# A change to a kernel

A Trainium2 kernel in raw Bass. Each change is traced through the code before it is run; then its result is given, and at the end why.

## The inputs

From the reference program:

~~~python
D_MODEL = 1024
BATCH = 1
SEQ = 512
DEPTH = 2
DEC_BATCH = 8
DEC_SEQ = 1
PAST_LEN = 256
PAGE_SIZE = 128
HEAD_DIM = 64
D_PLE = 256
A_HEADS = 8
A_BRANCHES = ((128, 1), (512, 4), (2048, 16))
A_WIN_MAX = max(w for w, _ in A_BRANCHES)
B_HEADS = 4
B_DK = 64
B_DV = 128
B_GATE_RANK = 16
B_GATE_TAU = 16.0
B_CHUNK = 64
C_HEADS = 16
C_KV_HEADS = 4
C_IDX_HEADS = 8
C_IDX_DIM = 64
C_TOPK_MAX = 256
D_FF = ((8 * D_MODEL + 3 * 256 - 1) // (3 * 256)) * 256
N_BUCKETS = 32
REL_MAX_DIST = A_WIN_MAX
BIAS_HEADS = max(A_HEADS, C_HEADS)
Q_BLOCK = 128
NORM_EPS = 1e-6
N_AB = (DEPTH + 1) // 2
N_C = DEPTH // 2
AB_SPLITS = (A_HEADS * HEAD_DIM, A_HEADS * HEAD_DIM, A_HEADS * HEAD_DIM,
             B_HEADS * B_DK, B_HEADS * B_DK, B_HEADS * B_DV, B_GATE_RANK, B_HEADS * B_DV)
C_SPLITS = (C_HEADS * HEAD_DIM, C_KV_HEADS * HEAD_DIM, C_KV_HEADS * HEAD_DIM,
            C_IDX_HEADS * C_IDX_DIM, C_IDX_DIM, C_IDX_HEADS)
~~~

The reference program's inputs, by name, type and shape:

~~~text
x_prompt: float32 [1, 512, 1024]
x_sample: float32 [8, 1, 1024]
cache_a_k: float32 [1, 8, 256, 8, 64]
cache_a_v: float32 [1, 8, 256, 8, 64]
state_b: float32 [1, 8, 4, 64, 128]
cache_c_k: float32 [1, 20, 128, 4, 64]
cache_c_v: float32 [1, 20, 128, 4, 64]
cache_c_ik: float32 [1, 20, 128, 64]
page_table: int32 [8, 2]
p_prompt: float32 [2, 1, 512, 256]
p_sample: float32 [2, 8, 1, 256]
rel_bias: float32 [32, 16]
g_mix: float32 [2, 1024]
w_in_ab: float32 [1, 1024, 3088]
a_q_norm: float32 [1, 64]
a_k_norm: float32 [1, 64]
b_gate_w2: float32 [1, 16, 256]
b_gate_b: float32 [1, 256]
b_out_norm: float32 [1, 128]
w_out_ab: float32 [1, 1024, 1024]
w_in_c: float32 [1, 1024, 2120]
c_q_norm: float32 [1, 64]
c_k_norm: float32 [1, 64]
c_ik_norm: float32 [1, 64]
w_out_c: float32 [1, 1024, 1024]
g_ffn: float32 [2, 1024]
w_ff1: float32 [2, 1024, 2816]
w_ff3: float32 [2, 1024, 2816]
w_ff2: float32 [2, 2816, 1024]
g_ple: float32 [2, 1024]
w_ple_gate: float32 [2, 1024, 1024]
w_ple_proj: float32 [2, 256, 1024]
~~~

## The kernel

This version passes the check below. Parts that the changes do not touch are left out, as marked.

~~~python
import math
from contextlib import ExitStack
import numpy as np
import concourse.bass as bass
from concourse import mybir
from concourse.alu_op_type import AluOpType as ALU
F32 = mybir.dt.float32
F32R = mybir.dt.float32r
I32 = mybir.dt.int32
ACT = mybir.ActivationFunctionType
AX = mybir.AxisListType
P = 128
DM, KC = 1024, 8
SEQ, NS = 512, 8
NT = SEQ + NS
HALF = NT // 2
DFF, FC = 2816, 22
DPLE = 256
HD = 64
# ... lines 20 to 26 left out
GC = 64
NCH = SEQ // GC
TOPK_P, TOPK_S = 128, 64
RW = 640
# ... lines 31 to 45 stand in the diff
W_UP0 = W_OUT0 + KC
W_DN0 = W_UP0 + 2 * FC
W_PR0 = W_DN0 + 3 * KC
W_G0 = W_PR0 + 2
W_C = W_G0 + KC
W_OUT1 = W_C + C_BLOCKS
W_UP1 = W_OUT1 + KC
W_DN1 = W_UP1 + 2 * FC
W_PR1 = W_DN1 + 3 * KC
W_G1 = W_PR1 + 2
Y_BQ, Y_BK, Y_BV, Y_V, Y_BG, Y_Q, Y_K = 0, 2, 4, 8, 12, 16, 20
# ... lines 57 to 66 left out
def build(nc, a):
    ctx = ExitStack()
    def sb(name, shape, dt=F32, scope=None):
        return (scope or ctx).enter_context(nc.sbuf_tensor(name, shape, dt))
    sems = {}
    def S(name):
        if name not in sems:
            sems[name] = ctx.enter_context(nc.semaphore(name))
        return sems[name]
    with ctx:
        x = sb("x", [P, KC, NT])
        act_hi = sb("act_hi", [P, KC, NT], F32R)
        act_lo = sb("act_lo", [P, KC, NT], F32R)
        w_raw = sb("w_raw", [P, 2, DM])
        w_hi = sb("w_hi", [P, 2, DM], F32R)
        w_lo = sb("w_lo", [P, 2, DM], F32R)
# ... lines 83 to 91 left out
        colsel = sb("colsel", [NS, P])
        sqsum = sb("sqsum", [P, NT])
# ... lines 94 to 99 stand in the diff
        nrs = sb("nrs", [P, NT])
        pt = (tmp[:, 0, 0:SEQ], tmp[:, 1, 0:SEQ], rs[:, 0, 0:SEQ], rs[:, 1, 0:SEQ])
# ... lines 102 to 213 left out
        owC = sb("owC", [P, 8, NS], scope=sC)
        sc8 = sb("sc8", [NS, NK], scope=sC)
# ... lines 216 to 221 stand in the diff
        v_sum = sb("v_sum", [P, 7, DM // 2], scope=sV)
        sV.close()
# ... lines 224 to 226 left out
        xn = sb("xn", [P, KC, NT], scope=sN)
# ... lines 228 to 230 left out
        p_raw = sb("p_raw", [P, 2, NT], scope=sP)
        p_hi = sb("p_hi", [P, 2, NT], F32R, scope=sP)
        p_lo = sb("p_lo", [P, 2, NT], F32R, scope=sP)
        t1_sum = sb("t1_sum", [P, 4, HALF], scope=sP)
# ... lines 235 to 243 stand in the diff
            return t[:, 4 * k:4 * k + 4, HALF * half:HALF * half + HALF]
        B11 = (act_quarter(act_hi, 0, 0), act_quarter(act_lo, 0, 0))
        T1 = (act_quarter(act_hi, 0, 1), act_quarter(act_lo, 0, 1))
        B21 = (act_quarter(act_hi, 1, 0), act_quarter(act_lo, 1, 0))
        B22 = (act_quarter(act_hi, 1, 1), act_quarter(act_lo, 1, 1))
# ... lines 249 to 294 stand in the diff
                UP_POOL += [("low", V_A12, f + 1)]
                UP_DVE += [("sum", V_S4, f + 1), ("low", V_S2, f + 1)]
            UP_ACT += [("e", f, 0), ("e", f, 1), ("e", f, 2)]
# ... lines 298 to 303 left out
        def count_of(order, l, *key):
            return len(order) * l + order.index(key) + 1
        def done(name, l, f):
            return count_of(UP_ORDER, l, name, f)
        def v_low_wait(eng, l, k, f):
            if k in MAIN:
                eng.wait_ge(S("up_pool"), count_of(UP_POOL, l, "low", k, f))
# ... lines 311 to 319 left out
        PS = ctx.enter_context(nc.psum_tensor("PS", [P, 8, 512], F32))
        def sample_out_a(r):
            return PS[HD * r:HD * r + HD, 6, 256:320].rearrange("p (t r b) -> p t r b", t=4, r=2)[:, :, r]
        def halves(t):
            return t.rearrange("p (h n) -> p h n", h=2)
        def slot(s):
            return PS[:, 2 * s:2 * s + 2, 0:HALF]
# ... lines 327 to 340 left out
        zeros_of = fresh.unsqueeze(1).to_broadcast([P, 2, SEQ])
        def three(t, third):
# ... lines 343 to 354 stand in the diff
            dict(b0=B_C, y=yC, n=C_BLOCKS, shift=0, normed=((4, 5, 8), (6, 8, 9), (10, 18, 11)),
                 order=tuple((n,) for n in range(C_BLOCKS)), y_rs=17),
# ... lines 357 to 378 left out
        def head_bias(queue, p, par, dst, h):
            src = bass.AP(tensor=a["rows"].tensor, offset=2 * h * RW + P - 1,
# ... lines 381 to 386 left out
        def _(sp):
# ... lines 388 to 404 left out
            def weights(b0, b1, place=0):
                def one(b, s):
                    sp.wait_ge(S("w_lo"), b - 1)
                    sp.dma_start(w_raw[:, s, :], a["w"][b + place if place else b]).then_inc(S(f"w_raw{s}"), 16)
                n = (b1 - b0) // 2
                if n:
                    with sp.Fori(0, n) as j:
                        for u in range(2):
                            one(j * 2 + (b0 + u), (b0 + u) % 2)
# ... lines 414 to 424 stand in the diff
                        v_low_wait(sp, who, V_A12, g)
                    else:
                        v_low_wait(sp, who, V_A22, g)
                sp.dma_start(v_raw[:, N % 3, :], a["w"][LAYERS[l]["w_up"] + n]).then_inc(S(f"v_raw{N % 3}"), 16)
            def down_weights(l, d):
                L = LAYERS[l]
                b, g = L["down"] + d, min(d // 4, 5)
                c0, n = GROUPS[g]
                many = 2 if g < 5 else 4
                m0 = many * (d - 4 * g)
                b0 = L["w_down"] + 3 * m0 + c0 // 8
                cols = slice(c0 % 8 * P, (c0 % 8 + n) * P)
                src = a["w"][b0:b0 + 3 * (many - 1) + 1:3, :, cols].rearrange("m p c -> p m c")
                sp.wait_ge(S("w_lo"), b - 1)
                sp.dma_start(w_raw[:, b % 2, :].rearrange("p (m c) -> p m c", m=many),
# ... lines 440 to 460 stand in the diff
                for d in range(FC - 2, DN):
                    down_weights(l, d)
                weights(L["gate"], L["gate"] + KC, L["w_gate"] - L["gate"])
# ... lines 464 to 557 left out
        def _(pool):
# ... lines 559 to 564 left out
            def low(b, s):
                pool.wait_ge(S("w_hi"), b + 1)
                in_halves(w_lo[:, s, :], w_raw[:, s, :], w_hi[:, s, :].bitcast(F32),
                          ALU.subtract).then_inc(S("w_lo"), 1)
            def blocks(b0, n):
                with pool.Fori(0, n - 1, 2) as j:
                    for u in range(2):
                        low(j + (b0 + u + 2), (b0 + u) % 2)
# ... lines 573 to 614 left out
                finish(last, last)
            def last_low(l):
# ... lines 617 to 624 stand in the diff
                                   ALU.subtract).then_inc(S("up_pool"), 1)
            def ffn(l):
                L = LAYERS[l]
# ... lines 628 to 641 stand in the diff
                pool.wait_ge(S("w_lo"), L["down"] + DN)
                if l == 0:
                    blocks(L["down"] + DN - 2, KC)
                    low(B_C, B_C % 2)
                    pool.wait_ge(S("w_lo"), B_C + 2)
# ... lines 647 to 651 left out
            other = (slice(HD, P), slice(0, HD))
# ... lines 653 to 664 left out
            def split_q(pair, par):
                hi, twin, lo, t = place_a(pair, par)
# ... lines 667 to 738 left out
        def _(pe):
# ... lines 740 to 776 left out
            def act_chunk(k):
                def wait(c):
                    pe.wait_ge(S("n_lo"), NORMED[k] + c + 1)
                return wait
# ... lines 781 to 870 left out
            def ffn(l):
                L = LAYERS[l]
                f0 = FREE_V * l + 1
                def out_block(j, u, **by):
                    pe.wait_ge(S("free_v"), j + (f0 + u))
                    block_products(j + (L["out"] + u), (L["out"] + u) % 2, u, by.get("chunks", EVERY), act_hi, act_lo,
                                   arrived=by.get("arrived"), step=by.get("step"))
# ... lines 878 to 894 left out
                for o in range(KC):
                    b = L["proj"] + o // 4
                    if o >= 2:
                        pe.wait_ge(S("up_act"), count_of(UP_ACT, l, "pp", o - 2))
                    block_products(b if o % 4 == 0 else None, b % 2, o % 2,
                                   [(o % 4 * 2 + c, c) for c in range(2)], p_hi, p_lo,
                                   inc="w_used" if o % 4 == 3 else "part")
                    if o == 2:
                        norm_sum(3 * l + 1)
# ... lines 904 to 910 stand in the diff
                    elif name == "P3":
# ... lines 912 to 927 stand in the diff
                                           start=fresh_bank and j == 0 and i == 0, stop=j == 3 and i == 2,
                                           skip_group_check=True)
                    mm.then_inc(S("u_p"), 1)
                def down(g, m):
# ... lines 932 to 934 left out
                    pe.wait_ge(S("w_lo"), b + 1)
                    pe.wait_ge(S("up_dve"), count_of(UP_DVE, l, "h_low", c0 + n - 1))
                    pe.wait_ge(S("free_v"), f0 + 8 + KC * g + m)
                    for half in range(2):
                        cols = slice(HALF * half, HALF * half + HALF)
                        for c in range(n):
                            j = m % (2 if g < 5 else 4) * n + c
                            place = (c0 + c) % KC
                            for i, (w, r) in enumerate(((w_hi, h_hi), (w_hi, h_lo), (w_lo, h_hi))):
                                mm = pe.matmul(PS[:, 4 + 2 * at + half, 0:HALF], w[:, b % 2, j * P:(j + 1) * P],
# ... lines 945 to 964 stand in the diff
                    down(4, m)
                for m in range(KC):
                    down(5, m)
# ... lines 968 to 979 left out
            def by_chunk(b, s, place, order, signals=0, arrived=None):
                pe.wait_ge(S("w_lo"), b + 1)
                for k, c in enumerate(order):
                    if arrived is not None:
                        arrived(c)
                    for half in range(2):
                        cols = slice(HALF * half, HALF * half + HALF)
# ... lines 987 to 1335 left out
        def _(act):
# ... lines 1337 to 1347 left out
            def high(b, s, slot_used=True):
                act.wait_ge(S(f"w_raw{s}"), b * 8 + (16 - 8 * s))
                if slot_used:
                    act.wait_ge(S("w_used"), b - 1)
                act.activation(w_hi[:, s, :], w_raw[:, s, :], ACT.Copy).then_inc(S("w_hi"), 1)
# ... lines 1353 to 1444 left out
            def ffn(l):
                L = LAYERS[l]
                v0 = FREE_V * l + 2
                for m in range(KC):
                    high(L["out"] + m + 2, (L["out"] + m) % 2)
                    if m == 0:
                        act.dma_start(p_raw[:], a["pT"][l]).then_inc(S("p_in"), 16)
                    if m == 3:
                        act.wait_ge(S("p_in"), 16 * (l + 1))
                        act.activation(p_hi[:], p_raw[:], ACT.Copy).then_inc(S("p_hi"), 1)
# ... lines 1455 to 1459 left out
                def project(o):
                    if o % 4 == 3:
                        act.wait_ge(S("w_used"), L["proj"] + o // 4 + 1)
# ... lines 1463 to 1484 stand in the diff
                        src = v_raw[:, N % 3, at:at + DM // 2]
                    else:
                        act.wait_ge(S("up_dve"), count_of(UP_DVE, l, "sum", k, f))
# ... lines 1488 to 1502 stand in the diff
                    act.activation(sqsum[:, HALF * (f % 2):HALF * (f % 2) + HALF], PS[:, BZ, 0:HALF],
# ... lines 1504 to 1550 stand in the diff
                        up_high(f + 1, V_S1)
                    gate_first(f)
# ... lines 1553 to 1560 stand in the diff
                high(L["down"] + DN - 3, (L["down"] + DN - 3) % 2)
                h_high(FC - 1)
                for b in range(L["down"] + DN - 2, L["down"] + DN):
# ... lines 1564 to 1869 left out
        def _(dve):
# ... lines 1871 to 1884 left out
            def low(k, c):
                g = (V_MIX, V_FFN, V_PLE)[k % 3] + KC * (k // 3) + c
                dve.wait_ge(S("n_hi"), NORMED[k] + c + 1)
                dve.scalar_tensor_tensor(act_lo[:, c, :], x[:, c, :], vecs[:, g:g + 1], act_hi[:, c, :].bitcast(F32),
                                         ALU.mult, ALU.subtract).then_inc(S("n_lo"), 1)
# ... lines 1890 to 1893 left out
            def attention(pairs, base, xs, ps, stat, bias, between=None):
# ... lines 1895 to 1904 left out
                def scale(i):
# ... lines 1906 to 1925 left out
            def ffn(l):
                L = LAYERS[l]
                clear_sum()
                for m in range(KC):
                    dve.wait_ge(S("w_used"), L["out"] + m + 1)
                    dve.tensor_tensor(halves(x[:, m, :]), slot(m % 2), halves(x[:, m, :]),
                                      ALU.add).then_inc(S("free_v"), 1)
                    if m < KC - 1:
# ... lines 1934 to 1942 stand in the diff
                    a11, a12 = v_raw[:, first_raw % 3, 0:half], v_raw[:, first_raw % 3, half:DM]
                    a21, a22 = v_raw[:, second_raw % 3, 0:half], v_raw[:, second_raw % 3, half:DM]
# ... lines 1945 to 1948 left out
                    elif k == V_S2:
                        dve.wait_ge(S("up_dve"), count_of(UP_DVE, l, "sum", V_S1, f))
                        t, u, op = v_sum[:, V_S1, :], a11, ALU.subtract
                    elif k == V_S4:
                        dve.wait_ge(S("up_dve"), count_of(UP_DVE, l, "sum", V_S2, f))
# ... lines 1954 to 1956 left out
                    dve.tensor_tensor(v_sum[:, k, :], t, u, op).then_inc(S("up_dve"), 1)
                def up_low(f, k):
                    if k == V_S1:
                        dve.wait_ge(S("up_dve"), count_of(UP_DVE, l, "sum", V_S2, f))
                    elif k == V_S2:
                        dve.wait_ge(S("up_dve"), count_of(UP_DVE, l, "sum", V_S4, f))
                    dve.wait_ge(S("up_act"), count_of(UP_ACT, l, "high", k, f))
                    dve.tensor_tensor(v_lo[:, k, :], v_sum[:, k, :], v_hi[:, k, :].bitcast(F32),
                                      ALU.subtract).then_inc(S("up_dve"), 1)
                def normalized(c):
                    g = V_FFN + KC * l + c
                    ins = dve.scalar_tensor_tensor(xn[:, c, :], x[:, c, :], vecs[:, g:g + 1], nrs[:], ALU.mult, ALU.mult)
                    ins.then_inc(S("up_dve"), 1)
                def moving_sum(i, c):
                    b11, b12 = xn[:, c:c + 2, first], xn[:, c:c + 2, second]
                    b21, b22 = xn[:, 4 + c:6 + c, first], xn[:, 4 + c:6 + c, second]
                    t = [s[:, c:c + 2, :] for s in t_sum]
                    if i == 1:
                        dve.wait_ge(S("up_dve"), count_of(UP_DVE, l, "xn", c + 1))
                        args = b12, b11
                    elif i == 2:
                        dve.wait_ge(S("up_dve"), count_of(UP_DVE, l, "xn", 4 + c + 1))
                        args = b22, t[0]
                    elif i == 3:
                        args = b22, b12
                    else:
# ... lines 1983 to 1998 stand in the diff
                def combine(after, f, out, t, bank):
                    dve.wait_ge(S("u_p"), done(after, l, f))
                    dve.tensor_tensor(out, t, PS[:, bank, 0:HALF], ALU.add).then_inc(S("up_dve"), 1)
                def c22(f):
                    dve.wait_ge(S("up_dve"), count_of(UP_DVE, l, "p15", f))
                    combine("P7", f, sq[:, 1, second], p15, BX)
# ... lines 2005 to 2011 stand in the diff
                    combine("P5", f, p15, p1_of(f), BY)
                def snapshot_2(f):
# ... lines 2014 to 2024 stand in the diff
                    dve.tensor_tensor(h_lo[:, f % KC, :], tmp[:, 0, :], h_hi[:, f % KC, :].bitcast(F32),
                                      ALU.subtract).then_inc(S("up_dve"), 1)
                def down(g, m):
                    n = KC * g + m
                    if last_of_block(g, m):
                        dve.wait_ge(S("w_used"), down_block(l, g, m) + 1)
                    else:
                        dve.wait_ge(S("part"), d_place(l, g, m))
                    if g:
                        dve.wait_ge(S("free_v"), d0 + n - KC + 1)
                    dve.tensor_tensor(halves(x[:, m, :]), slot(2 + n % 2), halves(x[:, m, :]),
                                      ALU.add).then_inc(S("free_v"), 1)
                def block_low(b):
                    dve.wait_ge(S("w_hi"), b + 1)
                    s, n = b % 2, DM // 2
# ... lines 2040 to 2087 stand in the diff
                        up_low(f, V_S3)
                        if f - 1 >= DG:
# ... lines 2090 to 2111 stand in the diff
                        up_sum(f + 1, V_S3)
                c22(FC - 1)
                down(4, 2)
# ... lines 2115 to 2499 left out
def kernel(**inputs):
# ... lines 2501 to 2504 left out
    def blocks(w):
        k, m = w.shape
        pad = np.zeros((k, -m % P), f32)
        w = np.concatenate([w, pad], axis=1)
        return w.reshape(k // P, P, -1, P).transpose(2, 1, 0, 3).reshape(-1, P, k)
# ... lines 2510 to 2521 left out
        up = np.stack([blocks(i["w_ff1"][l]), blocks(i["w_ff3"][l])], axis=1)
        down = np.concatenate([i["w_ff2"][l], np.zeros((3 * DM - DFF, DM), f32)], axis=0)
# ... lines 2524 to 2531 left out
    by_chunk = [i[n][l].reshape(KC, P).T for n in ("g_mix", "g_ffn", "g_ple") for l in range(2)]
# ... lines 2533 to 2536 left out
        np.ones((P, 1), f32)], axis=1)
# ... lines 2538 to 2572 left out
    tensors["rows"] = nc.dram_tensor("scratch_rows", (24, 2, RW), F32, kind="Internal").ap()
# ... lines 2574 to 2588 left out
~~~

## The check

Each version is built for the chip and then run in the instruction-level simulator with its race detector on. The run must end, and the outputs must be finite and agree with the reference within bounds. A version can fail by a data race, a semaphore race, a deadlock, NaN or inf, wrong values, a read of memory that it has not written, or a refusal by the build. The simulator fills memory that was never written with NaN and refuses most reads of bytes that still belong to an earlier tile.

## Change 1, to the kernel above

~~~diff
--- before.py
+++ after.py
@@ -31,15 +31,19 @@
 AB_BLOCKS = 25
 C_BLOCKS = 18
 DG, DN = 4, 22
+FS = 4
+UP = 2 * FS
 B_AB = 0
 B_OUT0 = B_AB + AB_BLOCKS
 B_PR0 = B_OUT0 + KC
-B_D0 = B_PR0 + 2
+B_UP0 = B_PR0 + 2
+B_D0 = B_UP0 + UP
 B_G0 = B_D0 + DN
 B_C = B_G0 + KC
 B_OUT1 = B_C + C_BLOCKS
 B_PR1 = B_OUT1 + KC
-B_D1 = B_PR1 + 2
+B_UP1 = B_PR1 + 2
+B_D1 = B_UP1 + UP
 B_G1 = B_D1 + DN
 N_BLOCKS = B_G1 + KC
 W_OUT0 = AB_BLOCKS
@@ -94,6 +98,9 @@
         sq = sb("sq", [P, 2, NT])
         sR = ExitStack()
         t4_lo = sb("t4_lo", [P, 4, HALF], F32R, scope=sR)
+        sR.close()
+        sR = ExitStack()
+        t4_sum = sb("t4_sum", [P, 4, HALF], scope=sR)
         sR.close()
         rs = sb("rs", [P, 2, NT])
         tmp = sb("tmp", [P, 2, NT])
@@ -216,6 +223,9 @@
         wk8 = sb("wk8", [NS, NK], scope=sC)
         sC.close()
         t_hi = sb("t_hi", [P, 3, 4, HALF], F32R)
+        sT = ExitStack()
+        t23_sum = sb("t23_sum", [P, 2, 4, HALF], scope=sT)
+        sT.close()
         t_lo = sb("t_lo", [P, 2, 4, HALF], F32R)
         v_hi = sb("v_hi", [P, 7, DM // 2], F32R)
         sV = ExitStack()
@@ -235,9 +245,7 @@
         sP.close()
         h_lo = sb("h_lo", [P, KC, NT], F32R)
         pp = sb("pp", [P, KC, NT])
-        def quarters(t):
-            return t.rearrange("p i n -> p (i n)").rearrange("p (c n) -> p c n", c=4)
-        t_sum = (t1_sum[:], quarters(tmp[:]), quarters(sq[:]), quarters(p_raw[:]))
+        t_sum = (t1_sum[:], t23_sum[:, 0], t23_sum[:, 1], t4_sum[:])
         first, second = slice(0, HALF), slice(HALF, NT)
         V_A11, V_A12, V_A22, V_S1, V_S2, V_S4, V_S3 = range(7)
         def act_quarter(t, k, half):
@@ -249,46 +257,54 @@
         T2 = (t_hi[:, 0], t_lo[:, 0])
         T3 = (t_hi[:, 1], t_lo[:, 1])
         T4 = (t_hi[:, 2], t4_lo[:])
-        MOVING = ("B11", "T1", "B21", "T2", "B22", "T3", "T4")
-        moving = dict(zip(MOVING, (B11, T1, B21, T2, B22, T3, T4)))
+        moving = dict(B11=B11, T1=T1, B21=B21, T2=T2, B22=B22, T3=T3, T4=T4)
+        LATER = ("T2", "T3", "T4", "T1")
         def moving_place(name, c):
-            return 2 * MOVING.index(name) + c // 2 + 1
+            return KC + 2 * LATER.index(name) + c // 2 + 1
         PRODUCT = dict(P1=(V_A11, "B11", 2, True), P2=(V_A12, "B21", 2, False), P3=(V_S4, "B22", 1, False),
                        P4=(V_A22, "T4", 0, False), P5=(V_S1, "T1", 1, True), P6=(V_S2, "T2", 0, True),
                        P7=(V_S3, "T3", 0, False))
         BX, BY, BZ = 0, 1, 2
-        UP_ORDER = []
-        for f in range(FC):
-            UP_ORDER += [("P1", f)] + ([("P4", f - 1)] if f else []) + [(n, f) for n in ("P5", "P2", "P6", "P3", "P7")]
-        UP_ORDER.append(("P4", FC - 1))
         MAIN = (V_A11, V_A12, V_A22)
         SUMS = (V_S1, V_S2, V_S4, V_S3)
-        UP_POOL = [("low", k, 0) for k in MAIN]
-        UP_ACT = [("high", k, 0) for k in MAIN + SUMS]
-        UP_ACT += [("pp", o) for o in range(KC)]
-        UP_ACT += [("p1", 0)]
-        UP_DVE = [("sum", k, 0) for k in SUMS] + [("low", k, 0) for k in SUMS]
-        UP_DVE += [("xn", c) for c in range(4)] + [("t", 1, 0), ("t", 1, 2)] + [("xn", c) for c in range(4, KC)]
-        UP_DVE += [("t", 2, 0), ("t", 2, 2), ("p15", 0), ("t", 3, 0), ("t", 3, 2), ("u2", 0), ("t", 4, 0), ("t", 4, 2)]
-        UP_DVE += [("c12", 0)]
-        for f in range(FC):
+        UP_ORDER = [("B12", 0)]
+        for f in range(FS, FC):
+            UP_ORDER += [("P1", f)] + ([("P4", f - 1)] if f > FS else []) + [(n, f) for n in ("P5", "P2", "P6", "P3", "P7")]
+        UP_ORDER.append(("P4", FC - 1))
+        UP_POOL = [("low", k, FS) for k in MAIN]
+        UP_ACT = [("pp", o) for o in range(KC)]
+        UP_DVE = [("xn", c) for c in range(KC)] + [("t", 1, 0), ("t", 1, 2), ("t", 2, 0), ("t", 2, 2)]
+        for f in range(FS):
+            UP_ACT += [("e", f, i) for i in range(3)]
+            UP_DVE += [("low", k, FS) for k in SUMS] if f == FS - 1 else []
+            UP_DVE += [("a", f)]
+            if f == 0:
+                UP_DVE += [("t", 3, 0), ("t", 3, 2), ("t", 4, 0), ("t", 4, 2)]
+            if f == FS - 2:
+                UP_ACT += [("high", k, FS) for k in MAIN + SUMS]
+                UP_DVE += [("sum", k, FS) for k in SUMS]
+            UP_ACT += [("h_high", f)]
+            UP_DVE += [("h", f), ("h_low", f)]
+        for f in range(FS, FC):
             more = f + 1 < FC
-            if f:
-                UP_ACT += [("high", V_S3, f), ("p1", f)]
-                UP_DVE += [("c22", f - 1), ("low", V_S3, f), ("c21", f - 1), ("h", f - 1), ("p15", f)]
+            if f > FS:
+                UP_ACT += [("high", V_S3, f)]
+                UP_DVE += [("c22", f - 1), ("low", V_S3, f), ("c21", f - 1), ("h", f - 1)]
+            UP_ACT += [("p1", f)]
+            UP_DVE += [("p15", f)]
             if more:
                 UP_ACT += [("high", V_A11, f + 1)]
                 UP_POOL += [("low", V_A11, f + 1)]
                 UP_DVE += [("sum", V_S1, f + 1)]
-            if f:
+            if f > FS:
                 UP_ACT += [("high", V_A22, f), ("h_high", f - 1)]
                 UP_POOL += [("low", V_A22, f)]
-                UP_DVE += [("h_low", f - 1), ("u2", f)]
+                UP_DVE += [("h_low", f - 1)]
+            UP_DVE += [("u2", f)]
             if more:
                 UP_ACT += [("high", V_S1, f + 1)]
                 UP_DVE += [("sum", V_S2, f + 1), ("low", V_S1, f + 1)]
-            if f:
-                UP_DVE += [("c12", f)]
+            UP_DVE += [("c12", f)]
             UP_ACT += [("g0", f)]
             if more:
                 UP_ACT += [("high", V_A12, f + 1), ("high", V_S2, f + 1)]
@@ -343,12 +359,12 @@
             return (t[:, 0, :], t[:, 1, :], sq[:, third, 0:SEQ])
         xsA, psA3, xsC, psC3 = three(xA, 0), three(pA, 1), three(xC, 1), three(pC, 0)
         LAYERS = (
-            dict(out=B_OUT0, down=B_D0, proj=B_PR0, gate=B_G0, w_up=W_UP0, w_down=W_DN0, w_proj=W_PR0, w_gate=W_G0),
-            dict(out=B_OUT1, down=B_D1, proj=B_PR1, gate=B_G1, w_up=W_UP1, w_down=W_DN1, w_proj=W_PR1, w_gate=W_G1),
+            dict(out=B_OUT0, up=B_UP0, down=B_D0, proj=B_PR0, gate=B_G0, w_up=W_UP0, w_down=W_DN0, w_proj=W_PR0, w_gate=W_G0),
+            dict(out=B_OUT1, up=B_UP1, down=B_D1, proj=B_PR1, gate=B_G1, w_up=W_UP1, w_down=W_DN1, w_proj=W_PR1, w_gate=W_G1),
         )
         D_ALL = KC * len(GROUPS)
         FREE_V = 8 + D_ALL + 8
-        NORMED = (0, 8, 22, 30, 38, 52)
+        NORMED = (0, 8, 24, 32, 40, 56)
         IN = (
             dict(b0=B_AB, y=yA, n=AB_BLOCKS, shift=-1, normed=((17, 25, 0),),
                  order=((0,), (1,), (2,), (3, 9), *((n,) for n in range(9, AB_BLOCKS))), y_rs=0),
@@ -414,11 +430,10 @@
                 if 2 * n < b1 - b0:
                     one(b1 - 1, (b1 - 1) % 2)
             def up_block(l, n):
-                N, f = 2 * FC * l + n, n // 2
+                N = 2 * (FC - FS) * l + n - UP
                 if N >= 3:
                     old = N - 3
-                    F = old // 2
-                    who, g = F // FC, F % FC
+                    who, g = old // (2 * (FC - FS)), FS + old // 2 % (FC - FS)
                     sp.wait_ge(S("up_dve"), count_of(UP_DVE, who, "sum", V_S3, g))
                     if old % 2 == 0:
                         v_low_wait(sp, who, V_A11, g)
@@ -440,21 +455,21 @@
                              src).then_inc(S(f"w_raw{b % 2}"), 16)
             def layer_weights(l, end, end_place):
                 L = LAYERS[l]
-                weights(L["out"] + 2, L["out"] + 4, 46 * l)
+                weights(L["out"] + 2, L["proj"], (W_OUT1 - B_OUT1) * l)
+                weights(L["proj"], L["up"], L["w_proj"] - L["proj"])
+                weights(L["up"], L["up"] + 4, L["w_up"] - L["up"])
                 for name, n in ((("kv_out", 32), ("s_out", 16)) if l == 0 else (("kv_out", 80),)):
                     sp.wait_ge(S(name), n)
-                sp.wait_ge(S("w_used"), L["out"] + 1)
-                for n in range(3):
+                for n in range(UP, UP + 3):
                     up_block(l, n)
-                weights(L["out"] + 4, L["proj"], 46 * l)
-                weights(L["proj"], L["down"], L["w_proj"] - L["proj"])
-                up_block(l, 3)
-                for d in range(2):
-                    down_weights(l, d)
-                for f in range(FC):
+                weights(L["up"] + 4, L["down"], L["w_up"] - L["up"])
+                down_weights(l, 0)
+                up_block(l, UP + 3)
+                down_weights(l, 1)
+                for f in range(FS, FC):
                     if f + 2 < FC:
                         up_block(l, 2 * f + 4)
-                    if 4 <= f and f - 2 < DN:
+                    if f - 2 < DN:
                         down_weights(l, f - 2)
                     if f + 2 < FC:
                         up_block(l, 2 * f + 5)
@@ -617,8 +632,7 @@
                 b = IN[l]["b0"] + IN[l]["n"] + 1
                 low(b, b % 2)
             def up_low(l, f, k):
-                n = 2 * f + (k == V_A22)
-                place = (2 * FC * l + n) % 3
+                place = (2 * (FC - FS) * l + 2 * (f - FS) + (k == V_A22)) % 3
                 at = DM // 2 * (k != V_A11)
                 pool.wait_ge(S("up_act"), count_of(UP_ACT, l, "high", k, f))
                 pool.tensor_tensor(v_lo[:, k, :], v_raw[:, place, at:at + DM // 2], v_hi[:, k, :].bitcast(F32),
@@ -628,14 +642,15 @@
                 blocks(L["out"], KC // 2)
                 pool.wait_ge(S("p_hi"), l + 1)
                 in_halves(p_lo[:], p_raw[:], p_hi[:].bitcast(F32), ALU.subtract).then_inc(S("p_lo"), 1)
-                blocks(L["out"] + KC // 2, 2)
+                blocks(L["out"] + KC // 2, KC // 2 + UP - 2)
+                low(L["down"] - 2, (L["down"] - 2) % 2)
                 for k in MAIN:
-                    up_low(l, 0, k)
-                blocks(L["out"] + KC // 2 + 2, 2)
-                for f in range(FC):
+                    up_low(l, FS, k)
+                low(L["down"] - 1, (L["down"] - 1) % 2)
+                for f in range(FS, FC):
                     if f + 1 < FC:
                         up_low(l, f + 1, V_A11)
-                    if f:
+                    if f > FS:
                         up_low(l, f, V_A22)
                     if f + 1 < FC:
                         up_low(l, f + 1, V_A12)
@@ -904,7 +919,7 @@
                 pe.wait_ge(S("up_act"), count_of(UP_ACT, l, "pp", KC - 1))
                 def product(name, f):
                     k, other, bank, fresh_bank = PRODUCT[name]
-                    if name == "P1" and f:
+                    if name == "P1" and f > FS:
                         pe.wait_ge(S("up_act"), count_of(UP_ACT, l, "g0", f - 1))
                     elif name == "P2":
                         pe.wait_ge(S("up_act"), count_of(UP_ACT, l, "p1", f))
@@ -912,16 +927,16 @@
                         pe.wait_ge(S("up_dve"), count_of(UP_DVE, l, "p15", f))
                     elif name == "P4":
                         pe.wait_ge(S("up_dve"), count_of(UP_DVE, l, "c22", f))
-                    elif name == "P5" and f:
+                    elif name == "P5" and f > FS:
                         pe.wait_ge(S("up_dve"), count_of(UP_DVE, l, "c12", f - 1))
-                    elif name == "P6" and f:
+                    elif name == "P6" and f > FS:
                         pe.wait_ge(S("up_dve"), count_of(UP_DVE, l, "c21", f - 1))
                     elif name == "P7":
                         pe.wait_ge(S("up_dve"), count_of(UP_DVE, l, "u2", f))
                     v_low_wait(pe, l, k, f)
                     r_hi, r_lo = moving[other]
                     for j in range(4):
-                        if f == 0 and j % 2 == 0:
+                        if f == FS and other in LATER and j % 2 == 0:
                             pe.wait_ge(S("n_lo"), NORMED[3 * l + 1] + moving_place(other, j))
                         for i, (w, r) in enumerate(((v_hi, r_hi), (v_hi, r_lo), (v_lo, r_hi))):
                             mm = pe.matmul(PS[:, bank, 0:HALF], w[:, k, j * P:(j + 1) * P], r[:, j, :],
@@ -945,20 +960,42 @@
                                                r[:, place, cols], start=c == 0 and i == 0,
                                                stop=c == n - 1 and i == 2)
                     mm.then_inc(S("w_used" if last_of_block(g, m) else "part"), 1)
-                for f in range(FC):
+                def gate_and_value(f):
+                    for u in range(2):
+                        b = L["up"] + 2 * f + u
+                        if f:
+                            pe.wait_ge(S("up_dve"), count_of(UP_DVE, l, "ah"[u], f - 1))
+                        if f == 0 and u == 0:
+                            by_chunk(b, b % 2, 2, range(KC), arrived=act_chunk(3 * l + 1))
+                        elif f < FS - 1:
+                            block_products(b, b % 2, 2 + u, EVERY, act_hi, act_lo)
+                        else:
+                            second_half_first(b, 2 + u)
+                def second_half_first(b, place):
+                    pe.wait_ge(S("w_lo"), b + 1)
+                    for half in (1, 0):
+                        cols = slice(HALF * half, HALF * half + HALF)
+                        for c in range(KC):
+                            for i, (w, r) in enumerate(((w_hi, act_hi), (w_hi, act_lo), (w_lo, act_hi))):
+                                mm = pe.matmul(PS[:, 2 * place + half, 0:HALF], w[:, b % 2, c * P:(c + 1) * P],
+                                               r[:, c, cols], start=c == 0 and i == 0, stop=c == KC - 1 and i == 2)
+                            if place == 3 and half == 1 and c == 3:
+                                mm.then_inc(S("u_p"), 1)
+                    mm.then_inc(S("w_used"), 1)
+                for f in range(FS):
+                    gate_and_value(f)
+                for f in range(FS, FC):
                     g, m = f // DG - 1, 2 * (f % DG)
                     product("P1", f)
-                    if f:
+                    if f > FS:
                         product("P4", f - 1)
                     product("P5", f)
                     product("P2", f)
                     product("P6", f)
                     product("P3", f)
-                    if g >= 0:
-                        down(g, m)
+                    down(g, m)
                     product("P7", f)
-                    if g >= 0:
-                        down(g, m + 1)
+                    down(g, m + 1)
                 down(4, 4)
                 product("P4", FC - 1)
                 for m in range(5, KC):
@@ -1463,22 +1500,22 @@
                     else:
                         act.wait_ge(S("part"), 32 * l + o - o // 4 + 1)
                     act.activation(halves(pp[:, o, :]), slot(o % 2), ACT.Copy).then_inc(S("up_act"), 1)
+                def normal_high(c):
+                    act.wait_ge(S("up_dve"), count_of(UP_DVE, l, "xn", c))
+                    act.activation(act_hi[:, c, :], xn[:, c, :], ACT.Copy).then_inc(S("n_hi"), 1)
                 def moving_high(name, c):
-                    if name in ("B11", "B21", "B22"):
-                        k, half = int(name[1]) - 1, int(name[2]) - 1
-                        act.wait_ge(S("up_dve"), count_of(UP_DVE, l, "xn", 4 * k + c + 1))
-                        src = xn[:, 4 * k + c:4 * k + c + 2, HALF * half:HALF * half + HALF]
-                    else:
-                        i = int(name[1])
-                        act.wait_ge(S("up_dve"), count_of(UP_DVE, l, "t", i, c))
-                        src = t_sum[i - 1][:, c:c + 2, :]
-                    act.activation(moving[name][0][:, c:c + 2, :], src, ACT.Copy).then_inc(S("n_hi"), 1)
+                    i = int(name[1])
+                    act.wait_ge(S("up_dve"), count_of(UP_DVE, l, "t", i, c))
+                    if i == 1:
+                        act.wait_ge(S("u_p"), done("B12", l, 0))
+                    act.activation(moving[name][0][:, c:c + 2, :], t_sum[i - 1][:, c:c + 2, :],
+                                   ACT.Copy).then_inc(S("n_hi"), 1)
                 def up_high(f, k):
-                    F = FC * l + f
+                    F = (FC - FS) * l + f - FS
                     name = {V_A11: "P1", V_A12: "P2", V_A22: "P4", V_S1: "P5", V_S2: "P6", V_S4: "P3", V_S3: "P7"}[k]
-                    if f:
+                    if f > FS:
                         act.wait_ge(S("u_p"), done(name, l, f - 1))
-                    if k in (V_A11, V_A12, V_A22):
+                    if k in MAIN:
                         N = 2 * F + (k == V_A22)
                         act.wait_ge(S(f"v_raw{N % 3}"), 16 * (N // 3 + 1))
                         at = DM // 2 * (k != V_A11)
@@ -1488,15 +1525,20 @@
                         src = v_sum[:, k, :]
                     act.activation(v_hi[:, k, :], src, ACT.Copy).then_inc(S("up_act"), 1)
                 def gated(f):
-                    act.wait_ge(S("up_dve"), count_of(UP_DVE, l, "c12", f))
-                    act.wait_ge(S("up_act"), count_of(UP_ACT, l, "g0", f))
+                    if f < FS:
+                        act.wait_ge(S("w_used"), L["up"] + 2 * f + 1)
+                        a, e = slot(2), halves(sq[:, 0, :])
+                    else:
+                        act.wait_ge(S("up_dve"), count_of(UP_DVE, l, "c12", f))
+                        act.wait_ge(S("up_act"), count_of(UP_ACT, l, "g0", f))
+                        a, e = tmp[:, 1, :], sq[:, 0, :]
                     if f:
                         act.wait_ge(S("up_dve"), count_of(UP_DVE, l, "h", f - 1))
-                    e = count_of(UP_ACT, l, "e", f, 0)
-                    act.activation(sq[:, 0, :], tmp[:, 1, :], ACT.Exp, scale=-1.0).then_inc(S("up_act"), 1)
-                    act.wait_ge(S("up_act"), e)
+                    n = count_of(UP_ACT, l, "e", f, 0)
+                    act.activation(e, a, ACT.Exp, scale=-1.0).then_inc(S("up_act"), 1)
+                    act.wait_ge(S("up_act"), n)
                     act.activation(sq[:, 0, :], sq[:, 0, :], ACT.Ln, bias=vecs[:, V_ONE:V_ONE + 1]).then_inc(S("up_act"), 1)
-                    act.wait_ge(S("up_act"), e + 1)
+                    act.wait_ge(S("up_act"), n + 1)
                     act.activation(sq[:, 0, :], sq[:, 0, :], ACT.Exp, scale=-1.0).then_inc(S("up_act"), 1)
                 def first_products(f):
                     act.wait_ge(S("u_p"), done("P1", l, f))
@@ -1504,47 +1546,51 @@
                                    ACT.Copy).then_inc(S("up_act"), 1)
                 def gate_first(f):
                     act.wait_ge(S("u_p"), done("P2", l, f))
-                    if f:
-                        act.wait_ge(S("up_dve"), count_of(UP_DVE, l, "a", f - 1))
+                    act.wait_ge(S("up_dve"), count_of(UP_DVE, l, "a", f - 1))
                     act.activation(tmp[:, 1, first], PS[:, BZ, 0:HALF], ACT.Copy).then_inc(S("up_act"), 1)
                 def h_high(f):
                     act.wait_ge(S("up_dve"), count_of(UP_DVE, l, "h", f))
                     if f >= KC:
                         act.wait_ge(S("w_used"), L["down"] + 4 * (f // DG - 1))
                     act.activation(h_hi[:, f % KC, :], tmp[:, 0, :], ACT.Copy).then_inc(S("up_act"), 1)
-                act.wait_ge(S("w_used"), L["out"] + 1)
-                for k in MAIN + SUMS:
-                    up_high(0, k)
                 act.wait_ge(S("free_v"), v0 + KC)
                 square(3 * l + 1, KC - 1)
                 for o in range(3):
                     project(o)
                 norm(3 * l + 1)
                 project(3)
+                high(L["up"], L["up"] % 2)
                 act.wait_ge(S("w_used"), L["proj"])
-                moving_high("B11", 0)
-                project(4)
-                moving_high("B11", 2)
-                project(5)
-                moving_high("T1", 0)
-                moving_high("T1", 2)
-                project(6)
-                moving_high("B21", 0)
-                moving_high("B21", 2)
-                project(7)
-                moving_high("T2", 0)
-                moving_high("T2", 2)
-                first_products(0)
-                for name in ("B22", "T3", "T4"):
-                    moving_high(name, 0)
-                    moving_high(name, 2)
-                for f in range(FC):
-                    if f:
+                for o in range(4, KC):
+                    project(o)
+                    normal_high(o - 4)
+                high(L["up"] + 1, (L["up"] + 1) % 2)
+                for c in range(4, KC):
+                    normal_high(c)
+                for f in range(FS):
+                    b = L["up"] + 2 * f + 2
+                    high(b, b % 2)
+                    gated(f)
+                    if f == FS - 3:
+                        for name in ("T2", "T3", "T4"):
+                            moving_high(name, 0)
+                            moving_high(name, 2)
+                    elif f == FS - 2:
+                        for k in MAIN + SUMS:
+                            up_high(FS, k)
+                    elif f == FS - 1:
+                        moving_high("T1", 0)
+                        moving_high("T1", 2)
+                    if f < FS - 1:
+                        high(b + 1, (b + 1) % 2)
+                    h_high(f)
+                for f in range(FS, FC):
+                    if f > FS:
                         up_high(f, V_S3)
-                        first_products(f)
+                    first_products(f)
                     if f + 1 < FC:
                         up_high(f + 1, V_A11)
-                    if f:
+                    if f > FS:
                         up_high(f, V_A22)
                         h_high(f - 1)
                     if f + 1 < FC:
@@ -1553,8 +1599,7 @@
                     if f + 1 < FC:
                         up_high(f + 1, V_A12)
                         up_high(f + 1, V_S2)
-                    if f >= DG - 1:
-                        high(L["down"] + f - DG + 1, (L["down"] + f - DG + 1) % 2)
+                    high(L["down"] + f - DG + 1, (L["down"] + f - DG + 1) % 2)
                     gated(f)
                     if f + 1 < FC:
                         up_high(f + 1, V_S4)
@@ -1934,9 +1979,9 @@
                         add_squares(3 * l + 1, m)
                 d0 = FREE_V * l + 2 + 8
                 def up_sum(f, k):
-                    F = FC * l + f
+                    F = (FC - FS) * l + f - FS
                     name = {V_S1: "P5", V_S2: "P6", V_S4: "P3", V_S3: "P7"}[k]
-                    if f:
+                    if f > FS:
                         dve.wait_ge(S("u_p"), done(name, l, f - 1))
                     first_raw, second_raw = 2 * F, 2 * F + 1
                     half = DM // 2
@@ -1983,16 +2028,15 @@
                         dve.wait_ge(S("up_dve"), count_of(UP_DVE, l, "t", 2, c))
                         args = b21, t[1]
                     dve.tensor_tensor(t[i - 1], *args, ALU.subtract).then_inc(S("up_dve"), 1)
+                def normal_low(c):
+                    dve.wait_ge(S("n_hi"), NORMED[3 * l + 1] + c + 1)
+                    dve.tensor_tensor(act_lo[:, c, :], xn[:, c, :], act_hi[:, c, :].bitcast(F32),
+                                      ALU.subtract).then_inc(S("n_lo"), 1)
                 def moving_low(name, c):
                     dve.wait_ge(S("n_hi"), NORMED[3 * l + 1] + moving_place(name, c))
-                    if name in ("B11", "B21", "B22"):
-                        k, half = int(name[1]) - 1, int(name[2]) - 1
-                        src = xn[:, 4 * k + c:4 * k + c + 2, HALF * half:HALF * half + HALF]
-                    else:
-                        src = t_sum[int(name[1]) - 1][:, c:c + 2, :]
                     hi, lo = moving[name]
-                    dve.tensor_tensor(lo[:, c:c + 2, :], src, hi[:, c:c + 2, :].bitcast(F32),
-                                      ALU.subtract).then_inc(S("n_lo"), 1)
+                    dve.tensor_tensor(lo[:, c:c + 2, :], t_sum[int(name[1]) - 1][:, c:c + 2, :],
+                                      hi[:, c:c + 2, :].bitcast(F32), ALU.subtract).then_inc(S("n_lo"), 1)
                 def p1_of(f):
                     return sqsum[:, HALF * (f % 2):HALF * (f % 2) + HALF]
                 p15, u2 = nrs[:, first], nrs[:, second]
@@ -2005,7 +2049,7 @@
                 def c21(f):
                     combine("P4", f, sq[:, 1, first], p1_of(f), BX)
                 def c12(f):
-                    dve.wait_ge(S("up_dve"), count_of(UP_DVE, l, *(("u2", f) if f else ("t", 4, 2))))
+                    dve.wait_ge(S("up_dve"), count_of(UP_DVE, l, "u2", f))
                     combine("P3", f, tmp[:, 1, second], u2, BY)
                 def snapshot_15(f):
                     dve.wait_ge(S("up_act"), count_of(UP_ACT, l, "p1", f))
@@ -2014,11 +2058,18 @@
                     combine("P6", f, u2, p1_of(f), BX)
                 def gated(f):
                     dve.wait_ge(S("up_act"), count_of(UP_ACT, l, "e", f, 2))
-                    dve.tensor_tensor(sq[:, 0, :], tmp[:, 1, :], sq[:, 0, :], ALU.mult).then_inc(S("up_dve"), 1)
+                    if f < FS:
+                        dve.tensor_tensor(halves(sq[:, 0, :]), slot(2), halves(sq[:, 0, :]), ALU.mult).then_inc(S("up_dve"), 1)
+                    else:
+                        dve.tensor_tensor(sq[:, 0, :], tmp[:, 1, :], sq[:, 0, :], ALU.mult).then_inc(S("up_dve"), 1)
                 def h_of(f):
+                    if f < FS:
+                        dve.wait_ge(S("up_dve"), count_of(UP_DVE, l, "a", f))
+                        dve.wait_ge(S("w_used"), L["up"] + 2 * f + 2)
+                        dve.tensor_tensor(halves(tmp[:, 0, :]), slot(3), halves(sq[:, 0, :]), ALU.mult).then_inc(S("up_dve"), 1)
+                        return
                     dve.wait_ge(S("up_dve"), count_of(UP_DVE, l, "c21", f))
-                    if f:
-                        dve.wait_ge(S("up_dve"), count_of(UP_DVE, l, "h_low", f - 1))
+                    dve.wait_ge(S("up_dve"), count_of(UP_DVE, l, "h_low", f - 1))
                     dve.tensor_tensor(tmp[:, 0, :], sq[:, 0, :], sq[:, 1, :], ALU.mult).then_inc(S("up_dve"), 1)
                 def h_low(f):
                     dve.wait_ge(S("up_act"), count_of(UP_ACT, l, "h_high", f))
@@ -2040,48 +2091,42 @@
                     dve.tensor_tensor(w_lo[:, s, 0:n], w_raw[:, s, 0:n], w_hi[:, s, 0:n].bitcast(F32), ALU.subtract)
                     dve.tensor_tensor(w_lo[:, s, n:DM], w_raw[:, s, n:DM], w_hi[:, s, n:DM].bitcast(F32),
                                       ALU.subtract).then_inc(S("w_lo"), 1)
-                for k in SUMS:
-                    up_sum(0, k)
-                for k in SUMS:
-                    up_low(0, k)
                 add_squares(3 * l + 1, KC - 1)
                 for name, n in ((("kv_out", 32), ("s_out", 16)) if l == 0 else (("kv_out", 80),)):
                     dve.wait_ge(S(name), n)
                 dve.wait_ge(S("n_rs"), 3 * l + 2)
-                for c in range(4):
+                normalized(0)
+                for c in range(1, KC):
                     normalized(c)
-                moving_low("B11", 0)
-                moving_sum(1, 0)
-                moving_low("B11", 2)
-                moving_sum(1, 2)
-                normalized(4)
-                normalized(5)
-                moving_low("T1", 0)
-                moving_low("T1", 2)
-                normalized(6)
-                normalized(7)
-                moving_sum(2, 0)
-                moving_low("B21", 0)
-                moving_sum(2, 2)
-                moving_low("B21", 2)
-                snapshot_15(0)
-                moving_low("T2", 0)
-                moving_low("T2", 2)
-                moving_sum(3, 0)
-                moving_low("B22", 0)
-                moving_sum(3, 2)
-                moving_low("B22", 2)
-                snapshot_2(0)
-                moving_sum(4, 0)
-                moving_low("T3", 0)
-                moving_sum(4, 2)
-                moving_low("T3", 2)
-                c12(0)
-                moving_low("T4", 0)
-                moving_low("T4", 2)
-                for f in range(FC):
-                    g, m = f // DG - 1, 2 * (f % DG)
-                    if f:
+                    normal_low(c - 1)
+                normal_low(KC - 1)
+                for i in (1, 2):
+                    for c in (0, 2):
+                        moving_sum(i, c)
+                for f in range(FS):
+                    if f == FS - 1:
+                        for k in SUMS:
+                            up_low(FS, k)
+                    gated(f)
+                    if f == 0:
+                        for i in (3, 4):
+                            for c in (0, 2):
+                                moving_sum(i, c)
+                    elif f == FS - 2:
+                        for k in SUMS:
+                            up_sum(FS, k)
+                    elif f == FS - 1:
+                        block_low(L["down"])
+                        moving_low("T1", 0)
+                        moving_low("T1", 2)
+                    h_of(f)
+                    h_low(f)
+                    if f == FS - 3:
+                        for name in ("T2", "T3", "T4"):
+                            moving_low(name, 0)
+                            moving_low(name, 2)
+                for f in range(FS, FC):
+                    if f > FS:
                         c22(f - 1)
                         if f - 1 >= DG:
                             down((f - 1) // DG - 1, 2 * ((f - 1) % DG))
@@ -2090,22 +2135,20 @@
                             down((f - 1) // DG - 1, 2 * ((f - 1) % DG) + 1)
                         c21(f - 1)
                         h_of(f - 1)
-                        snapshot_15(f)
+                    snapshot_15(f)
                     if f + 1 < FC:
                         up_sum(f + 1, V_S1)
-                    if f:
+                    if f > FS:
                         h_low(f - 1)
-                        snapshot_2(f)
+                    snapshot_2(f)
                     if f + 1 < FC:
                         up_sum(f + 1, V_S2)
                         up_low(f + 1, V_S1)
-                    if f:
-                        c12(f)
+                    c12(f)
                     if f + 1 < FC:
                         up_sum(f + 1, V_S4)
                         up_low(f + 1, V_S2)
-                    if f >= DG - 1:
-                        block_low(L["down"] + f - DG + 1)
+                    block_low(L["down"] + f - DG + 1)
                     gated(f)
                     if f + 1 < FC:
                         up_low(f + 1, V_S4)
~~~

### Trace

1. Hunks in order.
 - Constants: FS=4, UP=8. Eight plain `up` blocks enter the block numbering between proj and down.
 - `t4_sum` is placed over `t4_lo`/`rs`, and `t23_sum` over `t_lo`. `t_sum` is repointed.
 - LATER replaces MOVING. UP_ORDER, UP_POOL, UP_ACT and UP_DVE are rebuilt with a plain phase for f<4.
 - LAYERS gains `up`. NORMED becomes (0,8,24,32,40,56).
 - SP: `up_block` numbering and `layer_weights` order (w_raw, v_raw).
 - Pool: `up_low` place, and `ffn` lows on w_lo.
 - PE: `gate_and_value` and `second_half_first` on slots 2 and 3 (banks 4-7), plus the "B12" increment of u_p.
 - ACT: `normal_high`, a `gated` that reads PSUM, the order of `high`, and T1 last.
 - DVE: `normal_low`, `gated`/`h_of` from PSUM, and `block_low(L["down"])` moved into f==FS-1.

2. Block numbers for layer 0: B_OUT0=25, B_PR0=33, B_UP0=35, B_D0=43. The up blocks are 35..42. N_BLOCKS follows by the same sums.

3. Aliases. `t4_sum` is 4*260*4 = 4160 bytes and `rs` is 2*520*4 = 4160, so t4_sum, t4_lo and rs coincide. `moving_low("T4")` then writes lo over its own sum, element on element. ACT's read of the sum is over, because DVE waits `n_hi` first. `t23_sum[:, 0]` and `[:, 1]` match `t_lo` 0 and 1, which are the T2 and T3 lows, in the same way. t3 reads xn only and t4 reads t[1]. Both finish at f=0, before T2's low at f=1. No foreign bytes are overwritten there.

4. h_lo starts where p_raw starts, so chunks 0-1 lie on p_raw, 2-3 on p_hi, 4-5 on p_lo and 6-7 on t1_sum. Does h_low(0..3) destroy p_hi early? It waits on `h_high`, whose count lies after all eight `pp`, so the projections are over. t1_sum is used up at f=3, before h_low(6).
 xn may share bytes with h_hi; the lines are left out. Even then h_high(0) waits for ("h",0), counted after the four t3/t4 entries, and the lows of xn precede it on DVE.

5. Count lists against issue order.
 - ACT: pp×8; e×3 and h_high for f=0,1; at f=2 e×3, seven highs, h_high; f=3 e×3, h_high. The code gives the same.
 - DVE: xn×8, t1, t2; f=0 a, t3, t4, h, h_low; f=2 a, four sums, h, h_low; f=3 four lows, a, h, h_low. These agree with `ffn`.
 - n_hi: normal gives 8, then T2, T3, T4 give 9..14 and T1 15, 16. `moving_place("T1",0)` = 8+6+0+1 = 15. NORMED grows by 16, so the next base is 24.

6. v_raw. l=0, n=8 gives N=0; n=11 gives N=3, old=0, g=4, and it waits for the f=4 sum S3. l=1, n=8 gives N=36, old=33, who=0, g=4+16%18=20, odd, so A22 of f=20. That is block 33's owner. The dropped `w_used` wait of out+1 is replaced: SP has already waited `w_lo` >= 37 for block 38, and `high(36)` itself waited w_used >= 35.

7. PSUM. Gate goes to slot 2 (banks 4,5), value to slot 3 (banks 6,7). ACT's first Exp waits w_used up+2f+1, and DVE's multiply waits e(f,2). PE rewrites slot 2 after a(f-1) and slot 3 after h(f-1). `down` waits h_low(3), which follows both. Each DVE instruction takes one PSUM input only, so it is legal.
 T1 overwrites act_hi[:, 0:4, second]. `second_half_first` runs half 1 first and increments u_p after c==3 of block 42, and ACT waits done("B12"). That region is not read later in block 42.

8. Cycle check at f=3. DVE `moving_low("T1")` needs ACT's T1, which needs PE in block 42. PE needs h(2) and w_lo >= 43, and nothing from DVE's f=3. ACT's `high(43)` needs w_used >= 42, that is block 41, which is done by then. No cycle appears.

9. Now the w_lo writers. Pool: blocks(25,4) lowers 27..30; blocks(29,10) lowers 31..40; low(41); three `up_low`; low(42). DVE then lowers block 43 by `block_low(L["down"])`. Both increment `w_lo`. Are increment 43 (Pool, block 42) and increment 44 (DVE, block 43) ordered?
 Pool's low(42) waits w_hi >= 43 and stands behind up_low(FS) for the MAIN operands. DVE's `block_low` waits `w_hi` >= 44. ACT issues high(42) at f=2 and high(43) at f=3, so w_hi can be 44 while Pool is still in its subtractions.

10. Candidate closers of that gap.
 - high(43) waits its w_raw and `w_used` >= 42. The latter proves only that block 41 was used.
 - SP's `down_weights(l, 0)` waits `w_lo` >= 42, which is block 41's low.
 - DVE's gated(3) waits e(3,2); ACT behind it waits w_used >= 35+7 = 42, block 41 again.
 - DVE's up_low and up_sum at FS wait up_dve, up_act, and v_raw. The printed waits include no up_pool.
 - h_of(3), which waits w_used >= 43 and would order it, comes after `block_low`.
 None passes through Pool's low(42).

11. Consequence. With w_lo at 42, PE in `second_half_first(42, 3)` waits `w_lo` >= 43. DVE's increment for block 43 can meet it before Pool has written w_lo[:, 0] for block 42 (42%2=0), while DVE wrote slot 1. PE could then use the stale low part of block 40. Formerly Pool's last low was a proj block, used by PE and passed on through `pp` long before DVE's first block_low at f=3. That chain is gone. The handover back, `pool.wait_ge(S("w_lo"), L["down"] + DN)`, remains.

12. Remaining: ACT `high` runs 35..43, then D+1 at f=4 up to D+18 at f=21, then D+19..D+21, without a gap. The w_used increment inside `by_chunk` is in lines left out.

13. Weighing: space, counts, aliases and cycles hold in the printed lines. The one fault is an unordered pair of increments on w_lo from Pool and DVE, with a PE wait that either can meet. The data race on w_lo[:, 0] would be its effect on an unlucky schedule. A detector that judges ordering should report the semaphore first, so the forecast is a semaphore race.

Verdict before the run: it fails with a semaphore race (chance of passing: 14 in 100).

### Result

The version failed with a data race.

~~~text
RaceCondition: Single-core race (core 0)
READ(t1_sum) without proper synchronization with prior op WRITE(t1_sum) which is DVE instruction #321, but this READ is only synchronized with DVE instructions through #318.
Prior Instruction I-18536 : DVE TensorTensor wait:S[up_dve]>=2 out=[dt.float32@t1_sum_set:[[1040, 128], [1, 520]]] in=[dt.float32@xn_set+260:[[4160, 128], [520, 2], [1, 260]], dt.float32@xn_set:[[4160, 128], [520, 2], [1, 260]]] op=AluOpType.subtract  update:S[up_dve]++1
Current Instruction I-18540 : DVE TensorTensor wait:S[up_dve]>=6 out=[dt.float32@t23_sum_set:[[2080, 128], [1, 520]]] in=[dt.float32@xn_set+2340:[[4160, 128], [520, 2], [1, 260]], dt.float32@t1_sum_set:[[1040, 128], [1, 520]]] op=AluOpType.subtract  update:S[up_dve]++1
~~~

## Trying a fix

`moving_sum(2, 0)` reads `t1_sum`, which `moving_sum(1, 0)` wrote; the read waits only `up_dve` >= 6, from `count_of(UP_DVE, l, "xn", 4 + c + 1)`. The old list placed `xn` 4 to 7 behind both `t` 1 entries, so that wait covered them. The new `UP_DVE` starts with eight `xn`, making the sums entries 9 and 10. A repair must count `("t", 1, c)`, which also covers every `xn`; moving the list entries alone would falsify the issue order.

The change leaves another missing order, found in steps 9 to 11: DVE's `block_low(L["down"])` may increment `w_lo` before Pool's low of block 42, satisfying the matrix engine's wait for 43. DVE must first wait `w_lo` >= `L["down"]`, ordering its increment behind every counted one.

~~~diff
--- before.py
+++ after.py
@@ -2021,5 +2021,5 @@
                         args = b12, b11
                     elif i == 2:
-                        dve.wait_ge(S("up_dve"), count_of(UP_DVE, l, "xn", 4 + c + 1))
+                        dve.wait_ge(S("up_dve"), count_of(UP_DVE, l, "t", 1, c))
                         args = b22, t[0]
                     elif i == 3:
@@ -2117,4 +2117,5 @@
                             up_sum(FS, k)
                     elif f == FS - 1:
+                        dve.wait_ge(S("w_lo"), L["down"])
                         block_low(L["down"])
                         moving_low("T1", 0)
~~~

The second sums now wait for 9 and 10, both issued earlier, so the reads are ordered and no increment changes. The `w_lo` wait needs Pool's block 42; its `high` and the MAIN highs are issued at f=2, before anything that needs DVE's f=3, so no cycle appears. Spaces are unchanged. The risk is a further fault behind the first, most likely in left-out lines such as `by_chunk`'s increment or a reader of `rs`. A pass is more likely than not. Chance of passing: 77 in 100.

The patched version passed the check.

The run confirms that the two waits together pass; it tested neither alone, so no run proves the `w_lo` wait needed, and the patched version was not run on a chip. The patch cures the `t1_sum` fault. DVE's low of block 43 can no longer overlap Pool's low of block 42. "A repair must count" is too strong: issuing and listing both t 1 sums before `xn` 4 to 7 would also do. "DVE must first wait" is too strong as well: `block_low(L["down"])` placed after `h_of(3)` would follow the wait of `w_used` >= 43, and so the matrix engine's wait for block 42.

## Why change 1 failed

The order was there before the change by position: the wait stood at 16 and 18, past the writers' 13 and 14. The Trainium skill's VectorE page says that one queue does not make a read after write safe. It also measured that one intervening DVE op removes the stale read, and t(1, 2) stands between. So a chip is likely unharmed here, but that is not settled (not run).

The trace in hindsight. Step 5 stopped short. Its counts are right, but it checked only that `UP_DVE` agrees with issue order, and did not recompute the unchanged waits that are computed from it.

Step 3 looked at t3 and t4 but passed over i == 2. In step 13, "The one fault" is therefore false, and so is "counts hold" where it takes in the counts that waits name: the list positions are right, but the `i == 2` wait stops at 6 and 8, short of its writers at 9 and 10. False too is the forecast of a semaphore race, for the data race on `t1_sum` was reported first.

The w_lo argument of steps 9 to 11 stands on the printed lines. DVE's increment for block 43 was ordered neither after the matrix engine's wait nor after Pool's increment for block 42. The run stopped earlier, so no run showed it as a failure. The patched version does not have it: DVE waits for `L["down"]`, which Pool's low of block 42 supplies.

To carry over. When a list that turns names into semaphore counts is reordered, recompute every wait that uses it, unchanged ones included, and compare the number with the count of each operand's writer, on the same engine too.
